# A change to a kernel

A Trainium2 kernel in Tile. Each change is traced through the code before it is run; then its result is given, and at the end why.

## The inputs

From the reference program:

~~~python
D_MODEL = 2048
BATCH = 1
SEQ = 256
DEPTH = 2
N_A = max(1, DEPTH // 2)
N_B = DEPTH - N_A
A_HEAD_DIM = 128
A_HEADS = D_MODEL // A_HEAD_DIM
A_WIDTH = A_HEADS * A_HEAD_DIM
A_CHUNK = 64
B_HEAD_DIM = 128
B_HEADS = D_MODEL // (2 * B_HEAD_DIM)
B_WIDTH = B_HEADS * 2 * B_HEAD_DIM
Q_BLOCK = 128
D_FF = 4 * D_MODEL
PLE_DIM = 256
EPS = 1e-6
kernel_name = "yoco_hgrn2_diffattn_hybrid"
_drawn_inputs = setup_inputs
def setup_inputs(seed: int = 0) -> dict:
    key = jax.random.key(seed)
    ks = jax.random.split(key, 25)
    def normal(k, shape, scale):
        return scale * jax.random.normal(k, shape, jnp.float32)
    def gain(k, shape):
        return 1.0 + 0.02 * jax.random.normal(k, shape, jnp.float32)
    out_scale = (2.0 * DEPTH) ** -0.5
    return {
        "x": normal(ks[0], (BATCH, SEQ, D_MODEL), 1.0),
        "p": normal(ks[1], (DEPTH, BATCH, SEQ, PLE_DIM), 1.0),
        "ln_mix": gain(ks[2], (DEPTH, D_MODEL)),
        "ln_mlp": gain(ks[3], (DEPTH, D_MODEL)),
        "ln_ple": gain(ks[4], (DEPTH, D_MODEL)),
        "a_w_in": normal(ks[5], (N_A, D_MODEL, 4 * A_WIDTH), D_MODEL ** -0.5),
        "a_lb": normal(ks[6], (DEPTH + 1, A_WIDTH), 0.1),
        "a_onorm": gain(ks[7], (N_A, A_HEAD_DIM)),
        "a_w_out": normal(ks[8], (N_A, A_WIDTH, D_MODEL), A_WIDTH ** -0.5 * out_scale),
        "kv_norm": gain(ks[9], (D_MODEL,)),
        "w_k": normal(ks[10], (D_MODEL, B_WIDTH), D_MODEL ** -0.5),
        "w_v": normal(ks[11], (D_MODEL, B_WIDTH), D_MODEL ** -0.5),
        "k_norm": gain(ks[12], (2, B_HEAD_DIM)),
        "b_w_q": normal(ks[13], (N_B, D_MODEL, B_WIDTH), D_MODEL ** -0.5),
        "q_norm": gain(ks[14], (N_B, 2, B_HEAD_DIM)),
        "lam_q1": normal(ks[15], (N_B, B_HEAD_DIM), 0.1),
        "lam_k1": normal(ks[16], (N_B, B_HEAD_DIM), 0.1),
        "lam_q2": normal(ks[17], (N_B, B_HEAD_DIM), 0.1),
        "lam_k2": normal(ks[18], (N_B, B_HEAD_DIM), 0.1),
        "b_subln": gain(ks[19], (N_B, 2 * B_HEAD_DIM)),
        "b_w_out": normal(ks[20], (N_B, B_WIDTH, D_MODEL), B_WIDTH ** -0.5 * out_scale),
        "mlp_up": normal(ks[21], (DEPTH, D_MODEL, D_FF), D_MODEL ** -0.5),
        "mlp_down": normal(ks[22], (DEPTH, D_FF, D_MODEL), D_FF ** -0.5 * out_scale),
        "ple_proj": normal(ks[23], (DEPTH, PLE_DIM, D_MODEL), PLE_DIM ** -0.5 * out_scale),
        "ple_gate": normal(ks[24], (DEPTH, D_MODEL, D_MODEL), D_MODEL ** -0.5),
    }
def setup_inputs(seed=0):
    import zlib
    import numpy as np
    out = dict(_drawn_inputs(seed))
    spreads = {}
    factors = {'ln_mix': 5.615,
     'ln_mlp': 3.651,
     'ln_ple': 64.0,
     'a_lb': 8.0,
     'a_onorm': 8.0,
     'kv_norm': 21.737,
     'k_norm': 22.605,
     'q_norm': 22.38,
     'lam_k1': 2.8,
     'b_subln': 64.0,
     'lam_q2': 6.723,
     'lam_k2': 5.349}
    for name, (base, spread) in spreads.items():
        noise = np.random.default_rng([zlib.crc32(name.encode()), seed]).standard_normal(out[name].shape)
        drawn = base * np.exp(spread * noise) if base else spread * noise
        out[name] = __import__('jax').numpy.asarray(drawn.astype(out[name].dtype))
    for name, factor in factors.items():
        out[name] = (out[name] * factor).astype(out[name].dtype)
    return out
~~~

## The kernel

This version passes the check below. Parts that the changes do not touch are left out, as marked.

~~~python
import math
from contextlib import ExitStack
import numpy as np
import concourse.bass as bass
import concourse.tile as tile
from concourse import mybir
from concourse._compat import with_exitstack
F32 = mybir.dt.float32
F32R = mybir.dt.float32r
U8 = mybir.dt.uint8
AF = mybir.ActivationFunctionType
ALU = mybir.AluOpType
AX = mybir.AxisListType
P = 128
T = 256
D = 2048
KC = D // P
KCS = 2
CW = 512
NCH = KC // KCS
# ... lines 21 to 26 left out
C_MIX, C_MLP, C_PLE, C_KV, C_LB = (0, 16), (32, 48), (64, 80), 96, 112
C_ON, C_KN, C_QN, C_LAM, C_SUB = 160, 161, 163, 165, 169
N_SMALL = 171
@with_exitstack
def kernel_body(ctx: ExitStack, tc: tile.TileContext, a):
    nc = tc.nc
    PSUM = bass.MemoryType.PSUM
    const = ctx.enter_context(tc.tile_pool(name="const", bufs=1))
    wp = ctx.enter_context(tc.tile_pool(name="wp", bufs=3))
    s1 = ctx.enter_context(tc.tile_pool(name="s1", bufs=1))
    s2 = ctx.enter_context(tc.tile_pool(name="s2", bufs=1))
    pq = ctx.enter_context(tc.tile_pool(name="pq", bufs=1))
    ev = ctx.enter_context(tc.tile_pool(name="ev", bufs=2))
    mm = ctx.enter_context(tc.tile_pool(name="mm", bufs=3, space=PSUM))
    sm = ctx.enter_context(tc.tile_pool(name="sm", bufs=2, space=PSUM))
    nc.scalar.preload_act_table_set("natural_log_exp_and_others")
    sml = const.tile([P, N_SMALL], F32, name="sml")
    nc.scalar.dma_start(sml, a["small"])
    ones = const.tile([P, P], F32, name="ones")
    nc.vector.memset(ones, 1.0)
    ones_r = const.tile([P, P], F32R, name="ones_r")
    nc.vector.tensor_copy(ones_r, ones)
    epst = const.tile([P, 1], F32, name="epst")
    nc.vector.memset(epst, EPS)
    segm = const.tile([P, T], F32, name="segm")
    nc.gpsimd.memset(segm, 1.0)
    nc.gpsimd.memset(segm.rearrange("p (a i) -> p a i", i=64)[:, :, 0:1], 0.0)
    masks = const.tile([P, 8, P], U8, name="masks")
    cst = const.tile([P, P + 384 + 2], F32, name="cst")
    ident = cst[:, 0:P]
    cmask = cst[:, P:P + 384]
    e0 = cst[:, P + 384:P + 386]
    gens = []
    def pump():
        for it in list(gens):
            try:
                next(it)
            except StopIteration:
                gens.remove(it)
    def drain():
        while gens:
            pump()
    def bc(ap, n):
        return ap[:, None, :].broadcast_to([P, n, ap.shape[-1]])
    def chunk(src):
        raw = wp.tile([P, KCS, CW], F32, tag="raw", name="raw", bufs=4)
        nc.sync.dma_start(raw.rearrange("p a b -> p (a b)"), src)
        hi = wp.tile([P, KCS, CW], F32R, tag="hi", name="hi")
        lo = wp.tile([P, KCS, CW], F32R, tag="lo", name="lo")
        nc.scalar.copy(hi, raw)
        nc.vector.tensor_tensor(lo, raw, hi.bitcast(F32), ALU.subtract)
        return hi, lo
    def split(dst, k, src):
        nc.scalar.copy(dst[:, k, 0, :], src)
        nc.vector.tensor_tensor(dst[:, k, 1, :], src, dst[:, k, 0, :].bitcast(F32), ALU.subtract)
    def moving(pool):
        return pool.tile([P, KC, 2, T], F32R, tag="big", name="big")
    def mm_b(ps, hi, lo, rhs, pair, k0, first, last):
        for ml in range(2):
            m = 2 * pair + ml
            for k in range(KCS):
                st, en = first and k == 0, last and k == KCS - 1
                nc.tensor.matmul(ps[:, ml, :], hi[:, k, m * P:(m + 1) * P],
                                 rhs[:, k0 + k].rearrange("p a t -> p (a t)"), start=st, stop=False)
                nc.tensor.matmul(ps[:, ml, T:2 * T], lo[:, k, m * P:(m + 1) * P],
                                 rhs[:, k0 + k, 0, :], start=False, stop=en)
    def group_b(wsrc, g, rhs, evac, pump=None, c0=0, nch=NCH):
        ps = [mm.tile([P, 2, CW], F32, tag="mm", name="mmps") for _ in range(2)]
        w = []
        for c in range(nch):
            w.append(chunk(wsrc[g, c0 + c]))
            mm_b(ps[0], *w[c], rhs, 0, c * KCS, c == 0, c == nch - 1)
            for d in ([c] if c > 1 or nch == 1 else [0, 1] if c else []):
                mm_b(ps[1], *w[d], rhs, 1, d * KCS, d == 0, d == nch - 1)
            if pump:
# ... lines 102 to 134 stand in the diff
                sq = ev.tile([P, 2, T], F32, tag="t", name="t")
                nc.scalar.activation(sq, self.src[:, m:m + 2], AF.Square)
                if m == 0:
                    nc.vector.tensor_tensor(self.ss, sq[:, 0], sq[:, 1], ALU.add)
# ... lines 139 to 167 stand in the diff
        n = sq.shape[1]
        h = ev.tile([P, 2, 2 * T], F32R, tag="h", name="h", bufs=1)[:, :, :n]
        nc.scalar.copy(h[:, 0], sq)
        nc.vector.tensor_tensor(h[:, 1], sq, h[:, 0].bitcast(F32), ALU.subtract)
        return h
    def col_sums(h):
        ps = sm.tile([P, 512], F32, tag="sm", name="smps")[:, :h.shape[2]]
        for b in range(2):
            nc.tensor.matmul(ps, ones_r, h[:, b], start=b == 0, stop=b == 1)
        return ps
    def rsqrt(out, ps, scale):
        nc.scalar.activation(out, ps, AF.Ln, scale=scale, bias=epst)
        nc.scalar.activation(out, out, AF.Exp, scale=-0.5)
    def sigmoid(out, z, tmp):
        nc.scalar.activation(tmp, z, AF.Abs)
        nc.scalar.activation(tmp, tmp, AF.Exp, scale=-1.0)
        nc.scalar.activation(tmp, tmp, AF.Ln, bias=1.0)
        nc.vector.scalar_tensor_tensor(tmp, z, 0.0, tmp, ALU.min, ALU.subtract)
        nc.scalar.activation(out, tmp, AF.Exp)
    def halves(ps, out):
        t = ev.tile([P, 2, T], F32, tag="t", name="t")
        t = t[:, :ps.shape[1]]
        nc.scalar.copy(t, ps[:, :, T:2 * T])
        nc.vector.tensor_tensor(out, ps[:, :, 0:T], t, ALU.add)
# ... lines 192 to 209 stand in the diff
    praw = ev.tile([P, 2, T], F32, tag="t", name="praw")
    emb = Embed(0, praw, hg.tile([P, 2, 2, T], F32R, tag="accd", name="pt"))
    pp = emb.pp
    for g in range(4):
        emb.group(g)
        nc.sync.dma_start(xa[:, 4 * g:4 * g + 4], a["x_t"][:, 4 * g:4 * g + 4])
    nc.gpsimd.dma_start(cst, a["consts"])
    for b in range(2):
        mf = ev.tile([P, 4, P], F32, tag="u", name="mf")
# ... lines 219 to 225 stand in the diff
    def start():
        for f, g in ((nrm.split, 2), (nrm.split, 3), (nrm.square, 0), (nrm.square, 1), (nrm.square, 2),
# ... lines 228 to 234 stand in the diff
    nc.vector.tensor_tensor(lbm, alb[:, 0], alb[:, 1], ALU.max)
    nc.vector.tensor_tensor(lbm, lbm, alb[:, 2], ALU.max)
    lbe = const.tile([P, 3, 16], F32, name="lbe")
    nc.vector.tensor_tensor(lbe, alb, bc(lbm, 3), ALU.subtract)
    nc.scalar.activation(lbe, lbe, AF.Exp)
    lbs = const.tile([P, 16], F32, name="lbs")
    nc.vector.tensor_tensor(lbs, lbe[:, 0], lbe[:, 1], ALU.add)
    nc.vector.tensor_tensor(lbs, lbs, lbe[:, 2], ALU.add)
    nc.vector.reciprocal(lbs, lbs)
    lb = const.tile([P, 16], F32, name="lb")
    nc.vector.tensor_tensor(lb, lbe[:, 0], lbs, ALU.mult)
    nc.vector.tensor_scalar(lb, lb, 2.0 ** -60, None, ALU.max)
    omlb = const.tile([P, 16], F32, name="omlb")
    nc.vector.tensor_scalar(omlb, lb, -1.0, 1.0, ALU.mult, ALU.add)
    lamp = const.tile([P, 2], F32, name="lamp")
    lv = sml[:, C_LAM:C_LAM + 4].rearrange("p (a b) -> p a b", b=2)
    nc.vector.tensor_tensor(lamp, lv[:, :, 0], lv[:, :, 1], ALU.mult)
    lps = sm.tile([P, 512], F32, tag="sm", name="smps")
    nc.tensor.matmul(lps[:, 0:2], ones, lamp, start=True, stop=True)
    lame = const.tile([P, 2], F32, name="lame")
    nc.scalar.activation(lame, lps[:, 0:2], AF.Exp)
    nlam = const.tile([P, 1], F32, name="nlam")
    nc.vector.tensor_tensor(nlam, lame[:, 1:2], lame[:, 0:1], ALU.subtract)
    nc.vector.tensor_scalar(nlam, nlam, -LAM_INIT, None, ALU.add)
    gsub = const.tile([P, 2], F32, name="gsub")
    nc.vector.tensor_scalar(gsub, sml[:, C_SUB:C_SUB + 2], 1.0 - LAM_INIT, None, ALU.mult)
    omem = []
    with hs:
        H4 = [P, 2, 4, P]
        st = [dict() for _ in range(4)]
        def hgrn(j):
            s = st[j]
            k, q, G = s["k"], s["q"], s["G"]
            accd = hg.tile([P, 2, 4, P], F32, tag="accd", name="accd")
            acco = hg.tile([P, 4, P], F32, tag="acco", name="acco")
            if not omem:
                omem.append(moving(s2))
            O = omem[0]
            nc.gpsimd.memset(accd, 0.0)
            for _ in range(DELAY):
                yield
            for c in range(2):
                ps = sm.tile([P, 4, P], F32, tag="sm", name="smps")
                for h in range(4):
                    nc.tensor.matmul(ps[:, h], k[:, c, h], q[:, c, h], start=True, stop=True)
                nc.vector.copy_predicated(accd[:, c], bc(masks[:, 0], 4), ps)
            yield
            for li, h in enumerate(LEVELS):
                n = 4 * P // (2 * h)
                def early(t):
                    return bass.AP(tensor=t.tensor, offset=t.offset, ap=[t.ap[0], [4 * P + h, 2], [2 * h, n], [1, h]])
                def late(t):
                    return bass.AP(tensor=t.tensor, offset=t.offset + h,
# ... lines 288 to 290 left out
                E = hg.tile(H4, F32, tag="E", name="E", bufs=1)
                A = hg.tile([P, 4, P], F32, tag="A", name="A")
                B = hg.tile([P, 2, 4, 64], F32, tag="B", name="B")
                if h < 64:
                    r = bass.AP(tensor=G.tensor, offset=G.offset + h - 1, ap=[G.ap[0], [4 * P + 1, 2], [2 * h, n], [0, h]])
                    nc.vector.tensor_tensor(side(E, 0), r, side(G, 0), ALU.subtract)
                    nc.vector.tensor_tensor(side(E, 1), side(G, 1), r, ALU.subtract)
                    nc.scalar.activation(E, E, AF.Exp)
                else:
                    r = s["tot"][:, :, :, 0:1].broadcast_to([P, 2, 4, h])
                    nc.vector.tensor_tensor(side(E, 0), r, side(G, 0), ALU.subtract)
                    nc.scalar.activation(side(E, 0), side(E, 0), AF.Exp)
                    nc.scalar.activation(side(E, 1), side(G, 1), AF.Exp)
                yield
                Av = A.rearrange("p a (b two h) -> p two (a b) h", two=2, h=h)
                Bv = B.rearrange("p c a (b h) -> p c (a b) h", h=h)
                nc.vector.tensor_tensor(Av, early(E), early(k), ALU.mult)
                nc.vector.tensor_tensor(Bv, late(E), late(q), ALU.mult)
                yield
                ps = sm.tile([P, 4, 2, 64], F32, tag="sm", name="smps")
# ... lines 311 to 317 left out
                yield
            E = hg.tile(H4, F32, tag="E", name="E", bufs=1)
# ... lines 320 to 324 left out
            nc.vector.tensor_tensor(E.rearrange(seg, i=64), r, G.rearrange(seg, i=64), ALU.subtract)
            nc.scalar.activation(E, E, AF.Exp)
            nc.vector.tensor_tensor(A, E[:, 0], k[:, 0], ALU.mult)
            nc.vector.tensor_tensor(B, E[:, 1], q[:, 1], ALU.mult)
            yield
            ps = sm.tile([P, 4, P], F32, tag="sm", name="smps")
            for h in range(4):
                nc.tensor.matmul(ps[:, h], A[:, h], B[:, h], start=True, stop=True)
            nc.scalar.copy(acco, ps)
            while "v" not in s:
                yield
            vt = s["v"]
            for b in range(2):
                ps = sm.tile([P, 2, T], F32, tag="sm", name="smps")
                for i in range(2):
                    h = 2 * b + i
                    hs_ = slice(h * P, (h + 1) * P)
# ... lines 342 to 344 left out
                sq = ev.tile([P, 2, T], F32, tag="t", name="t")
                nc.scalar.activation(sq, ps, AF.Square)
                hl = two_parts(flat(sq))
                yield
                rsqrt(flat(sq), col_sums(hl), 1.0 / HD)
                on = ev.tile([P, 2, T], F32, tag="u", name="u")
                nc.vector.tensor_tensor(on, ps, sq, ALU.mult)
                nc.vector.scalar_tensor_tensor(on, on, sml[:, C_ON:C_ON + 1], s["sg"][:, 2 * b:2 * b + 2],
                                               ALU.mult, ALU.mult)
                split(O, slice(4 * j + 2 * b, 4 * j + 2 * b + 2), on)
                yield
        def project(g, tiled):
            z = hg.tile(H4, F32, tag="z", name="z", bufs=1)
            def evac(m, ps):
                m %= 4
                if tiled:
                    o = z.rearrange("p c h t -> p h c t")[:, m:m + 2]
                else:
                    o = z.rearrange("p c h t -> p (c h t)").rearrange("p (h c t) -> p h c t", h=4, c=2)[:, m:m + 2]
                t = ev.tile([P, 2, T], F32, tag="t", name="t")
                nc.scalar.copy(t, ps[:, :, T:2 * T])
                t, lo = (u.rearrange("p m (c t) -> p m c t", c=2) for u in (t, ps[:, :, 0:T]))
                nc.vector.tensor_tensor(t, lo, t, ALU.add)
                nc.vector.tensor_tensor(o, t, bc(RR[0], 2).rearrange("p m (c t) -> p m c t", c=2), ALU.mult)
            group_b(a["w_in"], g, xs, evac, pump)
            return z
        def do_f(j):
            s = st[j]
            z = project(4 + j, True)
            k = s["k"] = hg.tile(H4, F32, tag="k", name="k")
            G = s["G"] = hg.tile(H4, F32, tag="G", name="G")
            sigmoid(k, z, G)
            for h in range(4):
                hh = 4 * j + h
                nc.scalar.activation(z[:, :, h], k[:, :, h], AF.Identity, scale=omlb[:, hh:hh + 1],
                                     bias=lb[:, hh:hh + 1])
            nc.scalar.activation(k, z, AF.Copy, scale=-1.0, bias=1.0)
            nc.scalar.activation(z, z, AF.Ln)
            zf = z.rearrange("p c h t -> p (c h t)")
            Gf = G.rearrange("p c h t -> p (c h t)")
            for b in range(4):
                o = Gf[:, b * T:(b + 1) * T]
                if b < 2:
                    nc.vector.tensor_tensor_scan(o, segm, zf[:, b * T:(b + 1) * T], 0.0, ALU.mult, ALU.add)
                else:
                    nc.vector.tensor_tensor_scan(o, zf[:, b * T - 1:(b + 1) * T - 1], segm, 0.0, ALU.add, ALU.mult)
            tot = s["tot"] = hg.tile([P, 2, 4, 2], F32, tag="tot", name="tot")
            end = s["end"] = hg.tile([P, 2, 4, 2], F32, tag="end", name="end")
            last = "p h (d i) -> p h d i"
            nc.vector.tensor_copy(tot[:, 0], G[:, 0].rearrange(last, i=64)[:, :, :, 63])
            nc.vector.tensor_tensor(tot[:, 1], G[:, 1].rearrange(last, i=64)[:, :, :, 63],
                                    z[:, 1].rearrange(last, i=64)[:, :, :, 63], ALU.add)
            nc.vector.tensor_tensor(end[:, :, :, 0], tot[:, :, :, 0], tot[:, :, :, 1], ALU.add)
            nc.vector.tensor_copy(end[:, :, :, 1], tot[:, :, :, 1])
        def silu_group(g, tag, bufs, tiled):
            z = project(g, tiled)
            o = hg.tile(H4, F32, tag=tag, name=tag, bufs=bufs)
            t = hg.tile(H4, F32, tag="zt", name="zt", bufs=1)
            sigmoid(o, z, t)
            nc.vector.tensor_tensor(o, o, z, ALU.mult)
            return o
        def do_q(j):
            st[j]["q"] = silu_group(j, "q", 2, True)
# ... lines 408 to 414 stand in the diff
            st[j]["sg"] = sg.rearrange("p c h t -> p (c h t)").rearrange("p (h t) -> p h t", h=4)
        for fn, j in ((do_f, 0), (do_q, 0), (do_f, 1), (do_q, 1), (do_g, 0), (do_v, 0), (do_f, 2), (do_q, 2),
                      (do_g, 1), (do_v, 1), (do_f, 3), (do_q, 3), (do_g, 2), (do_v, 2), (do_g, 3), (do_v, 3)):
            fn(j)
        drain()
# ... lines 420 to 436 stand in the diff
            def ev_up(m, ps):
                u = ev.tile([P, 2, T], F32, tag="u", name="u")
                halves(ps, u)
                nc.vector.scalar_tensor_tensor(u, u, 0.0, bc(R[0], 2), ALU.max, ALU.mult)
                nc.scalar.activation(u, u, AF.Square)
                split(hid, slice(m, m + 2), u)
            for g in range(4):
# ... lines 444 to 479 stand in the diff
                for c in range(2):
                    hi, lo = (w.rearrange("p a (c b) -> p (a c) b", c=4) for w in chunk(a["w_pgl"][b, c]))
                    for k in range(8):
                        kc = 8 * c + k
                        nc.tensor.matmul(ps[:, 0, :], hi[:, k], xs[:, kc].rearrange("p a t -> p (a t)"),
# ... lines 485 to 501 stand in the diff
    class HeadNorm:
        def __init__(self, ps, gcol):
            self.gcol = gcol
            self.z = ev.tile([P, 2, T], F32, tag="u", name="u")
            scaled(ps, RR[0], self.z)
        def square(self):
            self.sq = ev.tile([P, 2, T], F32, tag="t", name="t")
            nc.scalar.activation(self.sq, self.z, AF.Square)
            self.h = two_parts(flat(self.sq))
        def apply(self, dst):
            rsqrt(flat(self.sq), col_sums(self.h), 1.0 / HD)
            for c in range(2):
                nc.vector.scalar_tensor_tensor(dst[:, c], self.z[:, c], sml[:, self.gcol + c:self.gcol + c + 1],
                                               self.sq[:, c], ALU.mult, ALU.mult)
    def two_heads(m, heads, dst, rest):
        heads[0].square()
        yield
        yield
        heads[0].apply(dst(m))
        heads[1].square()
        yield
        yield
        tail = [rest(m), rest(m + 2)]
        next(tail[0], None)
        heads[1].apply(dst(m + 2))
        yield
        next(tail[1], None)
        yield
        for t in tail:
            next(t, None)
            yield
    def evac_heads(gcol, dst, rest):
        heads = []
        def evac(m, ps):
            heads.append(HeadNorm(ps, gcol))
            if len(heads) == 2:
                gens.append(two_heads(m - 2, heads[:], dst, rest))
                heads.clear()
        return evac
    qTs = {}
    def q_dst(m):
        qTs[m] = at.tile([P, 2, T], F32, tag="qT", name="qT")
        return qTs[m]
    def weights(m):
        qT = qTs[m]
        L = at.tile([P, 2, 384], F32, tag="L", name="L")
        mx = at.tile([P, 2, 2], F32, tag="mx", name="mx")
        su = at.tile([P, 2, 2], F32, tag="su", name="su")
        seg = (slice(0, P), slice(P, 384))
        for c in range(2):
            lp = sm.tile([P, 512], F32, tag="sm", name="smps")
            nc.tensor.matmul(lp[:, 0:P], qT[:, c, 0:P], kT[:, m + c, 0:P], start=True, stop=True)
            nc.tensor.matmul(lp[:, P:384], qT[:, c, P:T], kT[:, m + c], start=True, stop=True)
            nc.vector.tensor_tensor(L[:, c], lp[:, 0:384], cmask, ALU.add)
            for t in range(2):
                nc.vector.tensor_reduce(mx[:, c, t:t + 1], L[:, c, seg[t]], axis=AX.X, op=ALU.max)
        nc.vector.tensor_scalar(mx, mx, -SCALE, None, ALU.mult)
        for c in range(2):
            for t in range(2):
                nc.scalar.activation(L[:, c, seg[t]], L[:, c, seg[t]], AF.Exp, scale=SCALE,
                                     bias=mx[:, c, t:t + 1], accum_out=su[:, c, t:t + 1])
        nc.vector.reciprocal(su, su)
        nc.vector.tensor_scalar(su[:, 1], su[:, 1], nlam, None, ALU.mult)
        for t in range(2):
            nc.vector.tensor_scalar(L[:, 0, seg[t]], L[:, 0, seg[t]], su[:, 0, t:t + 1], None, ALU.mult)
            nc.vector.scalar_tensor_tensor(L[:, 0, seg[t]], L[:, 1, seg[t]], su[:, 1, t:t + 1], L[:, 0, seg[t]],
                                           ALU.mult, ALU.add)
        yield
        tp = sm.tile([P, 512], F32, tag="sm", name="smps")
        for b in range(3):
            nc.tensor.transpose(tp[:, b * P:(b + 1) * P], L[:, 0, b * P:(b + 1) * P], ident)
        nc.scalar.copy(wT[:, m // 2], tp[:, 0:384])
    def attend(g, v):
        yield
        for i in range(2):
            h = 2 * g + i
            op = sm.tile([P, 2, T], F32, tag="sm", name="smps")
            for b in range(2):
                es = slice(i * T + b * P, i * T + (b + 1) * P)
                nc.tensor.matmul(op[:, b, :], v[:, 0, es], wT[:, h, 0:T], start=True, stop=False)
                nc.tensor.matmul(op[:, b, P:T], v[:, 1, es], wT[:, h, T:384], start=False, stop=True)
            sq = ev.tile([P, 2, T], F32, tag="t", name="t")
            nc.scalar.activation(sq, op, AF.Square)
            nc.vector.tensor_tensor(sq[:, 0], sq[:, 0], sq[:, 1], ALU.add)
            hl = two_parts(sq[:, 0])
            yield
            rr = ev.tile([P, T], F32, tag="rr", name="rr", bufs=1)
            rsqrt(rr, col_sums(hl), 1.0 / T)
            o = ev.tile([P, 2, T], F32, tag="u", name="u")
            for b in range(2):
                nc.vector.scalar_tensor_tensor(o[:, b], op[:, b], gsub[:, b:b + 1], rr, ALU.mult, ALU.mult)
            split(O, slice(2 * h, 2 * h + 2), o)
            yield
    ev_k = evac_heads(C_KN, lambda m: kT[:, m:m + 2], lambda m: iter(()))
    for g in range(4):
        group_b(a["w_k"], g, xkv, ev_k, pump)
        if g == 1:
            ps_.close()
    wT = pq.tile([P, 8, 384], F32, tag="pq", name="wT")
    at_stack = ExitStack()
    at = at_stack.enter_context(tc.tile_pool(name="at", bufs=2))
    ev_q = evac_heads(C_QN, q_dst, weights)
    for g in range(4):
# ... lines 605 to 611 stand in the diff
    xs, R = out_proj(a["w_bo"], O, s2, C_MLP[1])
    at_stack.close()
    with tc.tile_pool(name="em", bufs=1) as em:
# ... lines 615 to 626 stand in the diff
def _blocks(w, kcs=KCS, cw=CW):
    k, n = w.shape
    b = w.reshape(k // (kcs * P), kcs, P, n // cw, cw).transpose(3, 0, 2, 1, 4)
    return np.ascontiguousarray(b).reshape(n // cw, k // (kcs * P), P, kcs * cw)
def _cols(v):
    return np.ascontiguousarray(v.reshape(-1, P).T)
ORDER = np.concatenate([np.arange(P), np.arange(T - 1, P - 1, -1)])
def _constants():
    s, t = np.arange(P)[:, None], np.arange(P)[None, :]
    m = [s == t]
    for h in LEVELS:
        for half in range(2):
            t_ = t[:, t[0] % (2 * h) // h == 1 - half]
            m.append((s // (2 * h) == t_ // (2 * h)) & (s % (2 * h) // h == half))
    masks = np.concatenate(m, axis=1).astype(np.float32).reshape(P, 8, P)
    c = np.zeros((P, P + 384 + 2), np.float32)
    c[:, :P] = np.eye(P, dtype=np.float32)
    c[:, P:2 * P] = np.where(t <= s, 0.0, -3.0e38)
    c[:, 3 * P:4 * P] = np.where(t >= s, 0.0, -3.0e38)
    c[0, 4 * P:] = 1.0
    return masks, c
def kernel(**inputs):
    import concourse.bacc as bacc
    from concourse.bass_utils import run_bass_kernel_spmd
    i = {k: np.asarray(v) for k, v in inputs.items()}
    masks, consts = _constants()
    small = np.concatenate(
        [_cols(i["ln_mix"]), _cols(i["ln_mlp"]), _cols(i["ln_ple"]), _cols(i["kv_norm"]), _cols(i["a_lb"]),
         _cols(i["a_onorm"]), _cols(i["k_norm"]), _cols(i["q_norm"]), _cols(i["lam_q1"]), _cols(i["lam_k1"]),
# ... lines 656 to 661 stand in the diff
        "consts": consts,
        "w_in": _blocks(i["a_w_in"][0]),
        "w_ao": _blocks(i["a_w_out"][0]),
        "w_k": _blocks(i["w_k"]),
        "w_v": _blocks(i["w_v"]),
        "w_q": _blocks(i["b_w_q"][0]),
        "w_bo": _blocks(i["b_w_out"][0]),
    }
    for n in range(2):
        arrays[f"w_up{n}"] = _blocks(i["mlp_up"][n])
        arrays[f"w_dn{n}"] = _blocks(i["mlp_down"][n])
        arrays[f"w_pp{n}"] = _blocks(i["ple_proj"][n])
        arrays[f"w_pg{n}"] = _blocks(i["ple_gate"][n][:, :D - CW * n])
    arrays["w_pgl"] = _blocks(i["ple_gate"][1][:, D - CW:], 4 * KCS, CW // 4)
    nc = bacc.Bacc("TRN2", target_bir_lowering=False, num_devices=1)
# ... lines 677 to 685 stand in the diff
~~~

## The check

Each version is built for the chip and then run in the instruction-level simulator with its race detector on. The run must end, and the outputs must be finite and agree with the reference within bounds. A version can fail by a data race, a semaphore race, a deadlock, NaN or inf, wrong values, a read of memory that it has not written, or a refusal by the build. The simulator fills memory that was never written with NaN and refuses most reads of bytes that still belong to an earlier tile. Tile gives a tile its slot at its first write; tiles of one tag take their slots in the order in which the code first writes them, while other ready work may be reordered; a deadlock over slots is found when the kernel is built.

## Change 1, to the kernel above

~~~diff
--- before.py
+++ after.py
@@ -102,33 +102,33 @@
                 pump()
         for pair in range(2):
             evac(4 * (g % 4) + 2 * pair, ps[pair])
-    def group_a(wsrc, g, xs, rcol, dst, pump=None):
+    def group_a(wsrc, g, xs, evac, pump=None, c0=0, nch=NCH):
         ps = mm.tile([P, 2, CW], F32, tag="mm", name="mmps")
-        for c in range(NCH):
-            hi, lo = chunk(wsrc[g, c])
+        for c in range(nch):
+            hi, lo = chunk(wsrc[g, c0 + c])
             for tt in range(2):
                 ts = slice(tt * P, (tt + 1) * P)
                 for k in range(KCS):
                     kc = c * KCS + k
-                    st, en = kc == 0, kc == KC - 1
+                    st, en = kc == 0, kc == KCS * nch - 1
                     nc.tensor.matmul(ps[:, tt, :], xs[:, kc, 0, ts], hi[:, k], start=st, stop=False)
                     nc.tensor.matmul(ps[:, tt, :], xs[:, kc, 0, ts], lo[:, k], start=False, stop=False)
                     nc.tensor.matmul(ps[:, tt, :], xs[:, kc, 1, ts], hi[:, k], start=False, stop=en)
             if pump:
                 pump()
-        for tt in range(2):
-            nc.scalar.activation(dst[:, tt, :], ps[:, tt, :], AF.Copy, scale=rcol[:, tt, 0:1])
-    class Norm:
-        def __init__(self, src, outs):
-            self.src, self.outs = src, outs
-            self.ss = ev.tile([P, T], F32, tag="ss", name="ss", bufs=2)
-        def split(self, g, outs=None, half=(0, 4)):
-            for xs, col in outs or self.outs:
-                for m in range(4 * g + half[0], 4 * g + half[1]):
-                    gain = sml[:, col + m:col + m + 1]
-                    nc.scalar.activation(xs[:, m, 0, :], self.src[:, m], AF.Copy, scale=gain)
-                    nc.vector.scalar_tensor_tensor(xs[:, m, 1, :], self.src[:, m], gain,
-                                                   xs[:, m, 0, :].bitcast(F32), ALU.mult, ALU.subtract)
+        evac(g % 4, ps)
+    def scaled_a(box, dst):
+        def evac(g, ps):
+            for tt in range(2):
+                nc.scalar.activation(dst[:, tt, :], ps[:, tt, :], AF.Copy, scale=box[1][:, tt, 0:1])
+        return evac
+    class FirstNorm:
+        def __init__(self, src, xs, col):
+            self.src, self.xs, self.col = src, xs, col
+            self.ss = ev.tile([P, T], F32, tag="rn", name="ss", bufs=2)
+        def split(self, g):
+            for m in range(4 * g, 4 * g + 4):
+                gained(self.xs, m, self.src[:, m], self.col)
         def square(self, g):
             for b in range(2):
                 m = 4 * g + 2 * b
@@ -139,29 +139,63 @@
                 else:
                     for i in range(2):
                         nc.vector.tensor_tensor(self.ss, self.ss, sq[:, i], ALU.add)
-        def spread(self, g, box=None, col=False):
-            for o in self.outs:
-                for half in ((0, 2), (2, 4)):
-                    self.split(g, [o], half)
-                    yield
-            self.square(g)
-            yield
-            if box is not None:
-                yield from self.finish(box, col)
-        def finish(self, box, col=False):
+        def finish(self, box):
             ps = sm.tile([P, 512], F32, tag="sm", name="smps")
             nc.tensor.matmul(ps[:, :T], ones, self.ss, start=True, stop=True)
             r = ev.tile([P, T], F32, tag="rn", name="rn", bufs=2)
             rsqrt(r, ps[:, :T], 1.0 / D)
             box.append(r)
-            if col:
-                yield
-                pc = sm.tile([P, 512], F32, tag="sm", name="smps")
-                for tt in range(2):
-                    nc.tensor.matmul(pc[:, 2 * tt:2 * tt + 2], r[:, tt * P:(tt + 1) * P], e0, start=True, stop=True)
-                rc = ev.tile([P, 2, 2], F32, tag="rc", name="rc", bufs=2)
-                nc.vector.tensor_copy(rc, pc[:, :4].rearrange("p (a b) -> p a b", a=2))
-                box.append(rc)
+            yield
+            pc = sm.tile([P, 512], F32, tag="sm", name="smps")
+            for tt in range(2):
+                nc.tensor.matmul(pc[:, 2 * tt:2 * tt + 2], r[:, tt * P:(tt + 1) * P], e0, start=True, stop=True)
+            rc = ev.tile([P, 2, 2], F32, tag="rc", name="rc", bufs=2)
+            nc.vector.tensor_copy(rc, pc[:, :4].rearrange("p (a b) -> p a b", a=2))
+            box.append(rc)
+    def gained(xs, m, src, col):
+        gain = sml[:, col + m:col + m + 1]
+        nc.scalar.activation(xs[:, m, 0, :], src, AF.Copy, scale=gain)
+        nc.vector.scalar_tensor_tensor(xs[:, m, 1, :], src, gain, xs[:, m, 0, :].bitcast(F32), ALU.mult, ALU.subtract)
+    class Norm:
+        def __init__(self, outs, keep=None):
+            self.outs, self.keep = outs, keep
+            self.ss = ev.tile([P, 2, 4], F32, tag="ss", name="ss", bufs=2)
+        def spread(self, g, box=None):
+            t = ev.tile([P, 2, T], F32, tag="t", name="t")
+            for tt in range(2):
+                nc.scalar.activation(flat(t), x[:, tt, g * CW:(g + 1) * CW], AF.Square, accum_out=self.ss[:, tt, g:g + 1])
+            yield
+            turned = []
+            for b in range(2):
+                ps = sm.tile([P, 2, T], F32, tag="sm", name="smps")
+                for i in range(2):
+                    m = 4 * g + 2 * b + i
+                    for tt in range(2):
+                        nc.tensor.transpose(ps[:, i, tt * P:(tt + 1) * P], x[:, tt, m * P:(m + 1) * P], ident)
+                turned.append(ps)
+            for xs, col in self.outs:
+                for b, ps in enumerate(turned):
+                    for i in range(2):
+                        gained(xs, 4 * g + 2 * b + i, ps[:, i], col)
+                    yield
+            if self.keep is not None and g == 3:
+                for b, ps in enumerate(turned):
+                    nc.scalar.copy(self.keep[:, 2 * b:2 * b + 2], ps)
+            if box is not None:
+                yield from self.finish(box)
+        def finish(self, box):
+            rc = ev.tile([P, 2, 1], F32, tag="rc", name="rc", bufs=2)
+            nc.vector.tensor_reduce(rc, self.ss, axis=AX.X, op=ALU.add)
+            rsqrt(rc, rc, 1.0 / D)
+            dg = ev.tile([P, 2, P], F32, tag="dg", name="dg", bufs=1)
+            for tt in range(2):
+                nc.vector.tensor_scalar(dg[:, tt], ident, rc[:, tt, 0:1], None, ALU.mult)
+            ps = sm.tile([P, 512], F32, tag="sm", name="smps")
+            nc.tensor.matmul(ps[:, :T], ones, flat(dg), start=True, stop=True)
+            r = ev.tile([P, T], F32, tag="rn", name="rn", bufs=2)
+            nc.scalar.copy(r, ps[:, :T])
+            box.extend((r, rc))
+            yield
     def flat(t):
         return t.rearrange("p a t -> p (a t)")
     def two_parts(sq):
@@ -192,18 +226,23 @@
     def scaled(ps, r, out):
         halves(ps, out)
         nc.vector.tensor_tensor(out, out, bc(r, 2), ALU.mult)
-    def add_x(m, ps):
-        xm = x[:, m:m + 2]
-        nc.vector.tensor_tensor(xm, ps[:, :, 0:T], xm, ALU.add)
-        nc.vector.tensor_tensor(xm, ps[:, :, T:2 * T], xm, ALU.add)
+    def add_x(g, ps):
+        for tt in range(2):
+            xg = x[:, tt, g * CW:(g + 1) * CW]
+            nc.vector.tensor_tensor(xg, ps[:, tt], xg, ALU.add)
     class Embed:
-        def __init__(self, i, praw, pt):
-            self.i, self.pt = i, pt
-            self.pp = pq.tile([P, KC, T], F32, tag="pq", name="pp")
+        def __init__(self, i, praw, pt, turned=0):
+            self.i, self.pt, self.turned = i, pt, turned
+            self.pp = pq.tile([P, 2, D], F32, tag="pq", name="pp")
             nc.sync.dma_start(praw, a["p_t"][i])
             split(pt, slice(0, 2), praw)
         def group(self, g):
-            group_b(a["w_pp"][self.i], g, self.pt, lambda m, ps: halves(ps, self.pp[:, m:m + 2]), nch=1)
+            dst = self.pp[:, :, g * CW:(g + 1) * CW]
+            if g < 4 - self.turned:
+                group_a(a["w_pp"][self.i], g, self.pt, lambda g, ps: nc.scalar.copy(dst, ps), nch=1)
+            else:
+                group_b(a["w_pp"][self.i], g, self.pt,
+                        lambda m, ps: halves(ps, dst[:, m % 4 // 2].rearrange("p (m t) -> p m t", m=2)), nch=1)
     hs = ExitStack()
     hg = hs.enter_context(tc.tile_pool(name="hg", bufs=2))
     xa = s2.tile([P, KC, T], F32, tag="big", name="xa")
@@ -219,7 +258,7 @@
         nc.gpsimd.dma_start(mf, a["masks"][:, 4 * b:4 * b + 4])
         nc.gpsimd.tensor_copy(masks[:, 4 * b:4 * b + 4], mf)
     xs = moving(s1)
-    nrm = Norm(xa, [(xs, C_MIX[0])])
+    nrm = FirstNorm(xa, xs, C_MIX[0])
     nrm.split(0)
     nrm.split(1)
     RR = []
@@ -228,7 +267,7 @@
                      (nrm.square, 3)):
             f(g)
             yield
-        yield from nrm.finish(RR, True)
+        yield from nrm.finish(RR)
     gens.append(start())
     alb = sml[:, C_LB:C_LB + 48].rearrange("p (l h) -> p l h", l=3)
     lbm = const.tile([P, 16], F32, name="lbm")
@@ -408,7 +447,7 @@
             gens.append(hgrn(j))
         def do_v(j):
             v = hg.tile([P, 2, CW], F32, tag="v", name="v", bufs=1)
-            group_a(a["w_in"], 8 + j, xs, RR[1], v, pump)
+            group_a(a["w_in"], 8 + j, xs, scaled_a(RR, v), pump)
             st[j]["v"] = v
         def do_g(j):
             sg = silu_group(12 + j, "sg", 1, False)
@@ -420,17 +459,18 @@
         O = omem[0]
     s3 = ctx.enter_context(tc.tile_pool(name="s3", bufs=1))
     xp = ctx.enter_context(tc.tile_pool(name="xp", bufs=1))
-    x = xp.tile([P, KC, T], F32, name="x")
+    x = xp.tile([P, 2, D], F32, name="x")
+    xl = xp.tile([P, 4, T], F32, name="xl")
     for g in range(4):
-        nc.gpsimd.dma_start(x[:, 4 * g:4 * g + 4], a["x_t"][:, 4 * g:4 * g + 4])
+        nc.gpsimd.dma_start(x[:, :, g * CW:(g + 1) * CW], a["x_r"][:, :, g * CW:(g + 1) * CW])
     def out_proj(w, rhs, xs_pool, col):
         xs, box = moving(xs_pool), []
-        nrm = Norm(x, [(xs, col)])
+        nrm = Norm([(xs, col)])
         for g in range(4):
-            group_b(w, g, rhs, add_x, pump)
+            group_a(w, g, rhs, add_x, pump)
             gens.append(nrm.spread(g, box if g == 3 else None))
         return xs, box
-    def mlp(i, xs, R, hpools, out, mid=None):
+    def mlp(i, xs, R, hpools, out, mid=None, keep=None):
         up, down = a["w_up"][i], a["w_dn"][i]
         for qd in range(4):
             hid = moving(hpools[qd % 2])
@@ -444,36 +484,43 @@
                 group_b(up, 4 * qd + g, xs, ev_up, pump)
             if qd == 3:
                 xo, box = moving(out[0]), []
-                nrm = Norm(x, [(xo, out[1])])
+                nrm = Norm([(xo, out[1])], keep)
             if qd == 1 and mid:
                 emb = mid()
             for g in range(4):
                 if qd == 1 and mid:
                     emb.group(g)
-                group_b(down, g, hid, add_x, pump, c0=NCH * qd)
+                group_a(down, g, hid, add_x, pump, c0=NCH * qd)
                 if qd == 3:
                     gens.append(nrm.spread(g, box if g == 3 else None))
         return xo, box
     def ple(i, pl, xs, R, pp, after):
-        def chain(m, n, z):
-            t = pl.tile([P, 4, T], F32, tag="pt", name="pt", bufs=1)
-            t = t[:, :n]
-            nc.vector.tensor_tensor(z, z, bc(R[0], n), ALU.mult)
-            sigmoid(z, z, t)
-            yield
-            if m < 12:
-                yield
-                yield
-            nc.vector.tensor_tensor(z, z, pp[:, m:m + n], ALU.mult)
-            nc.vector.tensor_tensor(x[:, m:m + n], x[:, m:m + n], z, ALU.add)
-            yield
-            if m < 12:
-                yield
-            yield from after(m, n)
+        def gate(z):
+            t = pl.tile([P, 2, CW], F32, tag="pt", name="pt", bufs=1)
+            sigmoid(z, z, t.rearrange("p a b -> p (a b)")[:, :z.shape[1] * z.shape[2]].rearrange("p (a b) -> p a b", a=z.shape[1]))
+        def chain(g, z):
+            wait = 2 if g < 3 else 0
+            gate(z)
+            for _ in range(1 + wait):
+                yield
+            gs = slice(g * CW, (g + 1) * CW)
+            nc.vector.tensor_tensor(z, z, pp[:, :, gs], ALU.mult)
+            nc.vector.tensor_tensor(x[:, :, gs], x[:, :, gs], z, ALU.add)
+            for _ in range(wait):
+                yield
+            yield from after(g)
+        def chain_last(b, z):
+            nc.vector.tensor_tensor(z, z, bc(R[0], 1), ALU.mult)
+            gate(z)
+            yield
+            nc.vector.tensor_tensor(z[:, 0], z[:, 0], pp[:, b // 2, 3 * CW + b % 2 * T:3 * CW + (b % 2 + 1) * T], ALU.mult)
+            nc.vector.tensor_tensor(xl[:, b], xl[:, b], z[:, 0], ALU.add)
+            yield
+            nc.sync.dma_start(a["out_l"][:, b], xl[:, b])
         for g in range(4 - i):
-            z = pl.tile([P, 4, T], F32, tag="pz", name="pz", bufs=2)
-            group_b(a["w_pg"][i], g, xs, lambda m, ps: halves(ps, z[:, m % 4:m % 4 + 2]), pump)
-            gens.append(chain(4 * g, 4, z))
+            z = pl.tile([P, 2, CW], F32, tag="pz", name="pz", bufs=2)
+            group_a(a["w_pg"][i], g, xs, scaled_a(R, z), pump)
+            gens.append(chain(g, z))
         if i == 1:
             for b in range(4):
                 ps = mm.tile([P, 2, CW], F32, tag="mm", name="mmps")
@@ -485,17 +532,17 @@
                                          start=kc == 0, stop=False)
                         nc.tensor.matmul(ps[:, 0, T:2 * T], lo[:, k], xs[:, kc, 0, :], start=False, stop=kc == KC - 1)
                     pump()
-                z = pl.tile([P, 4, T], F32, tag="pz", name="pz", bufs=2)
-                halves(ps[:, 0:1], z[:, 0:1])
-                gens.append(chain(12 + b, 1, z[:, 0:1]))
+                z = pl.tile([P, 2, CW], F32, tag="pz", name="pz", bufs=2)[:, 0:1, 0:T]
+                halves(ps[:, 0:1], z)
+                gens.append(chain_last(b, z))
             drain()
     xs, R = out_proj(a["w_ao"], O, s3, C_MLP[0])
     xs, R = mlp(0, xs, R, (s1, s2), (s1, C_PLE[0]))
     xkv, xq = moving(s2), moving(s3)
-    nrm = Norm(x, [(xkv, C_KV), (xq, C_MIX[1])])
+    nrm = Norm([(xkv, C_KV), (xq, C_MIX[1])])
     RR = []
-    def feed(m, n):
-        return nrm.spread(m // 4, RR if m == 12 else None, True)
+    def feed(g):
+        return nrm.spread(g, RR if g == 3 else None)
     ps_ = ExitStack()
     ple(0, ps_.enter_context(tc.tile_pool(name="pl0", bufs=1)), xs, R, pp, feed)
     kT = s1.tile([P, 16, T], F32, tag="big", name="kT")
@@ -605,7 +652,7 @@
         group_b(a["w_q"], g, xq, ev_q, pump)
     for g in range(4):
         v = at.tile([P, 2, CW], F32, tag="vb", name="vb", bufs=1)
-        group_a(a["w_v"], g, xkv, RR[1], v, pump)
+        group_a(a["w_v"], g, xkv, scaled_a(RR, v), pump)
         if g == 0:
             O = moving(s1)
         gens.append(attend(g, v))
@@ -615,12 +662,13 @@
         praw, pt = em.tile([P, 2, T], F32, name="praw"), em.tile([P, 2, 2, T], F32R, name="pt")
         made = []
         def mid():
-            made.append(Embed(1, praw, pt))
+            made.append(Embed(1, praw, pt, 1))
             return made[0]
-        xs, R = mlp(1, xs, R, (s3, s1), (s3, C_PLE[1]), mid)
+        xs, R = mlp(1, xs, R, (s3, s1), (s3, C_PLE[1]), mid, xl)
     pp = made[0].pp
-    def store(m, n):
-        nc.sync.dma_start(a["out"][:, m:m + n], x[:, m:m + n])
+    def store(g):
+        gs = slice(g * CW, (g + 1) * CW)
+        nc.sync.dma_start(a["out"][:, :, gs], x[:, :, gs])
         yield
     with tc.tile_pool(name="pl1", bufs=1) as pl:
         ple(1, pl, xs, R, pp, store)
@@ -656,6 +704,7 @@
          _cols(i["lam_q2"]), _cols(i["lam_k2"]), _cols(i["b_subln"])], axis=1)
     arrays = {
         "x_t": np.ascontiguousarray(i["x"][0][ORDER].T.reshape(KC, P, T).transpose(1, 0, 2)),
+        "x_r": np.ascontiguousarray(i["x"][0][ORDER].reshape(2, P, D).transpose(1, 0, 2)),
         "p_t": np.ascontiguousarray(i["p"][:, 0][:, ORDER].transpose(0, 2, 1).reshape(2, 2, P, T).transpose(0, 2, 1, 3)),
         "small": np.ascontiguousarray(small),
         "masks": masks,
@@ -677,9 +726,11 @@
     a = {n: nc.dram_tensor(n, v.shape, mybir.dt.from_np(v.dtype), kind="ExternalInput").ap() for n, v in arrays.items()}
     for n in ("w_up", "w_dn", "w_pp", "w_pg"):
         a[n] = [a[n + "0"], a[n + "1"]]
-    a["out"] = nc.dram_tensor("out", (P, KC, T), F32, kind="ExternalOutput").ap()
+    a["out"] = nc.dram_tensor("out", (P, 2, D - CW), F32, kind="ExternalOutput").ap()
+    a["out_l"] = nc.dram_tensor("out_l", (P, 4, T), F32, kind="ExternalOutput").ap()
     with tile.TileContext(nc) as tc:
         kernel_body(tc, a)
     r = run_bass_kernel_spmd(nc, [arrays], core_ids=[0])
-    o = r.results[0]["out"]
-    return np.ascontiguousarray(o.transpose(1, 0, 2).reshape(D, T).T[ORDER])[None]
+    r = r.results[0]
+    o = np.concatenate([r["out"].transpose(1, 0, 2).reshape(T, D - CW), r["out_l"].transpose(2, 1, 0).reshape(T, CW)], axis=1)
+    return np.ascontiguousarray(o[ORDER])[None]
~~~

### Trace

1. Hunks in order.
- `group_a` takes `evac`, `c0`, `nch`; it uses one `mm` tile (2 banks).
- `scaled_a` is new.
- `FirstNorm` replaces the first `Norm`; its `ss` moves to `ev` tag `rn`.
- The new `Norm` has `ss` [P,2,4], transposes into two `sm` tiles, makes `rc` [P,2,1] and a new `ev` tag `dg` [P,2,P], and has optional `keep`.
- `add_x` and `Embed` become token-major; `pp` is [P,2,D].
- `x` is [P,2,D] and `xl` [P,4,T] is new in `xp`.
- `out_proj` and the mlp down projection use `group_a`.
- `ple` has `gate`, `chain`, `chain_last`; `pz` and `pt` are [P,2,CW].
- `feed`, `w_v`, `mid` and `store` follow.
- Host: `x_r`, `out` [P,2,1536], `out_l` [P,4,T], and the final join.

2. `group_a` loops. With `nch`=8, kc runs 0..15 and `en` is set at kc=15. With `nch`=1, kc is 0,1 and `en` is at 1. In each bank `ps[:, tt, :]` the first matmul has `start=st` at kc=0, then lo without start, then the second x part. One group lives in each bank, so no start clears another group. For the down projection, `wsrc[g, c0 + c]` with c0=8*qd reaches 31, and `w_dn` has 8192/256=32 blocks. The indices close.

3. `add_x`: `ps[:, tt]` is [P,512] and `xg` is [P,512]. There is one PSUM input, the other is in SBUF, and the output is SBUF fp32. Legal for the Vector engine.

4. Who writes `x` before `add_x`? The four gpsimd DMAs from `x_r`, one per column group. `x_r` holds token tt*128+p in [p,tt], in `ORDER`, which matches `ts` of the stationary operand. Closed.

5. `Norm.spread`, timing of the last group. Does a consumer read `xs` before it is written in code order? Group 3's spread is appended after `group_a`, and the next `group_b(up, 0, ...)` pumps after each chunk. Pump 1 squares, pump 2 writes kc 12,13, pump 3 writes kc 14,15, pump 4 runs `finish`. Chunk 6 reads kc 12,13 after six pumps, and `evac` reads R[0] after eight. Closed.

6. Same for `ple(0)` into `w_k`. Chain 3 has wait 0: pump 1 gate, pump 2 add and square, pumps 3 and 4 `xkv`, pumps 5 and 6 `xq`, pump 7 `finish`. `w_k` chunk 6 comes after pump 6, and HeadNorm reads RR[0] after pump 8. Chain 2 has wait 2: its square falls at pump 6, its transposes at 7, its last `xq` write at 10, its end at 11. That is pump 3 of chain 3, where the older generator runs first. So two spreads do not both hold `turned` tiles in code order. The `finish` tile of `sm` is written after every reader of `turned[0]`. No slot cycle.

7. Transposes: four [128,128] fp32 blocks into `ps`, 256*2*4=2048 bytes, one bank. All four are written before `gained` reads. The PSUM page says nothing accumulates across packed transposes; each element is overwritten. Values are column blocks of x turned to [d, token], as `xs` needs.

8. `finish`: `ss` gets columns 0..3 for both tt, one `accum_out` per group, all before the reduce of [P,2,4] to [P,2,1]. `rsqrt` gives the token scale. `ones` times diag(rc) puts rc[t] on every partition, column t. `ones` is symmetric, so the orientation is right. `box` holds (r, rc), and `box[1][:, tt, 0:1]` is a legal pointer scalar.

9. Tag `rn` with two slots: FirstNorm ss, its r, out_proj r, mlp r, RR r, and so on. Each third tile follows the last use of the first. Closed.

10. `Embed` with turned=1: group 3 uses `group_b`; m%4//2 is 0 or 1, and each half [P,512] holds two m of 256 tokens. `chain_last` reads `pp[:, b // 2, 1536 + b%2*256 ...]`: b=3 gives half 1, offset 1792 to 2048. Matches. `keep[:, 2*b:2*b+2]` writes all four `xl` columns at pump 4 of ple group 0, before any chain_last. Closed. `out_l` transposed (2,1,0) gives [token, b, p], d=128b+p. The join is right.

11. Space. `xl` adds 4096 bytes and `dg` 1024; `ss` falls from 2048 to 64. Is there room while the `at` pool is open? Bytes per partition, small tiles rounded to 32:
- const: `sml` 704, `ones` 512, `ones_r` 512, `epst` 32, `segm` 1024, `masks` 1024, `cst` 2080, lbm/lbe/lbs/lb/omlb 448, lamp/lame/nlam/gsub 128. Sum 6464.
- wp: raw 4*4096, hi 3*4096, lo 3*4096. Sum 40960.
- s1, s2, s3: 16*2*256*4=32768 each. Sum 98304.
- pq: 16384.
- ev: t 4096, u 4096, h 4096, rn 2048, rr 1024, dg 1024, ss 64, rc 64. Sum 16512.
- xp: x 16384, xl 4096. Sum 20480.
- Running total 199104.
- at: qT 2*2048, L 2*3072, vb 4096, mx and su 128. Sum 14464.
- Total 213568.

12. The Trainium skill's SBUF page gives 224 KiB active less 16 KiB of DMA scratch, about 208 KiB: 229376-16384=212992. The total is 576 bytes above. With rounding removed (about 270 bytes) it is still near 213300, above the limit.

13. Test of the sum against the passing code. Before, the same phase was 213568-4096-1024+1984=210432, which fits. Its `hg` phase was const 6464 + wp 40960 + s1,s2 65536 + pq 16384 + ev 17472 = 146816, plus hg: accd 8192, acco 4096, E 4096, A 4096, B 4096, z 4096, k 8192, G 8192, tot/end 256, q 8192, sg 4096, zt 4096, v 4096 = 65792. Total 212608, under 212992 by 384. The sum therefore agrees with the passing version, which already sat at the edge. The new `hg` phase is 211648 and fits.

14. Can anything be gone when `at` opens? `ps_.close()` at g == 1 frees pl0, and `hs` has ended; neither is counted. s3 and xp are entered on `ctx`, so both stay, `xl` included, although it is first written only in mlp(1). `ev` is on `ctx` as well, so `dg` stays. The other phases are smaller: pl0 adds 12288 to 199104, giving 211392; em adds 6144.

15. Weighing. Dataflow, indices, PSUM groups and pump order all close. The one finding is space: with `at` open, the new `xl` and `dg` bring the pools to 213568 bytes against 212992. It would be met at build on every schedule. The uncertainty is the exact usable figure, which the skill gives as approximate. The forecast is a refusal for lack of SBUF space.

Verdict before the run: the build refuses it (chance of passing: 20 in 100).

### Result

The version was refused by the build.

~~~text
ValueError: Not enough space for pool "at" with 14.125 kb per partition, max_allocated=0 in MemoryType.SB. There was 13.40625 kb per partition left
  Pool allocated at kernel.py:649
  line 732, in kernel: kernel_body(tc, a)
~~~

## Trying a fix

Steps 11 to 15 found it: pool `at` needs 14.125 kb, 14464 bytes, but 13.40625 kb, 13728, is left. The gap is 736 bytes, not 576. The 1024-byte `dg` can share the equal-sized `rr` slot, whose uses in `attend` do not interleave with `finish`.

~~~diff
--- before.py
+++ after.py
@@ -188,5 +188,5 @@
             nc.vector.tensor_reduce(rc, self.ss, axis=AX.X, op=ALU.add)
             rsqrt(rc, rc, 1.0 / D)
-            dg = ev.tile([P, 2, P], F32, tag="dg", name="dg", bufs=1)
+            dg = ev.tile([P, 2, P], F32, tag="rr", name="dg", bufs=1)
             for tt in range(2):
                 nc.vector.tensor_scalar(dg[:, tt], ident, rc[:, tt, 0:1], None, ALU.mult)
~~~

Dropping tag `dg` leaves 14752 bytes against 14464, 288 to spare; `pl0`, `pl1` and `em` need less. Sharing one slot cannot form a cycle in code order: `dg` is consumed by the next matmul and `rr` by the two operations that make `o`, neither across a yield. The remaining risk is a numerical or scheduling fault that the early build refusal hid. Chance of passing: 86 in 100.

The patched version passed the check.

The run confirms that the pools fit once `dg` has no tag of its own, and that nothing the refusal hid fails in the simulator; the patched version was not run on a chip. The patch cures the fault for the check, because the storage is really shared. It gives up only the chance for a `dg` and an `rr` to be live together. The printed code shows another place to mend, which was not tried: `xl` is not written before `at_stack.close()`, so its 4096 bytes could stand in a pool that is opened after that call.

## Why change 1 failed

The deciding rule is that a pool must fit in what the pools still open leave, whatever its own tiles need. The message shows it; that tiles of one tag share slots follows from the code's tile semantics.

What protected these lines before was slack around `at`, whose own tiles did not grow. The change adds 4096 bytes for `xl` and 1024 for `dg`, and the smaller `ss` returns 1984, a net growth of 3136. Without it, 2400 bytes would have been to spare. `xp` and `ev` stand on `ctx`, so neither is freed before `at` opens.

On a chip. The build refuses this version, so no program exists and nothing reaches a chip.

The trace in hindsight. Steps 11 and 12 decided it, with step 13 calibrating the sum on the passing kernel; the cause is the real one.

Step 12 is false in its margin: "The total is 576 bytes above". The true gap is 160 bytes larger. The need that step 11 gives for `at` is exact, so the difference lies in the other pools' total or in the assumed limit, and the printed text does not say which. The limit was taken from an approximate figure of the SBUF page, as step 15 admits. The margin of 384 bytes in step 13 and the comparison in step 15 rest on the same sum and limit, so they carry the same doubt.

Step 14 is false where it says that `xl` is "first written only in mlp(1)". That call only queues the generator; the copy into `keep` runs in `ple(1)`, as step 10 says. The storage of `xp` is reserved either way.

The patched version keeps the same transposes, pump order and `keep` copy, so its pass supports steps 2 to 10 in the simulator.

To carry over. When a change adds a tile or a tag to a pool that is still open when a later pool opens, add up in bytes every phase that opens a later pool and calibrate the sum on the passing version. If it does not fit, look for an existing tag at least as large whose slot can be shared, or for a tile that can move to a pool opened later.
